# A change to a kernel

A Trainium2 kernel in raw Bass. Each change is traced through the code before it is run; then its result is given, and at the end why.

## The inputs

From the reference program:

~~~python
D_MODEL = 1024
BATCH = 1
SEQ = 256
DEPTH = 1
PLE_DIM = 256
CHUNK = 128
A_GROUPS = 8
A_GROUP_DIM = D_MODEL // A_GROUPS
A_WIDTH = A_GROUPS * A_GROUP_DIM
B_HEADS = 8
B_QK_DIM = 64
B_V_DIM = 2 * B_QK_DIM
B_QK_WIDTH = B_HEADS * 2 * B_QK_DIM
B_WIDTH = B_HEADS * B_V_DIM
Q_BLOCK = 128
ROPE_THETA = 10000.0
LN_EPS = 1e-5
RMS_EPS = 1e-5
DEEPNORM_ALPHA = (2 * DEPTH) ** 0.25
DEEPNORM_BETA = (8 * DEPTH) ** -0.25
IN_SIZES = (A_WIDTH, A_WIDTH, A_WIDTH, B_QK_WIDTH, B_QK_WIDTH, B_WIDTH, B_WIDTH, D_MODEL, D_MODEL)
IN_WIDTH = sum(IN_SIZES)
IN_OFFSETS = tuple(int(o) for o in np.cumsum(IN_SIZES)[:-1])
B_V_OFFSET = 3 * A_WIDTH + 2 * B_QK_WIDTH
MLA_HEADS = 8
MLA_Q_LORA = 256
MLA_KV_LORA = 128
MLA_NOPE = 64
MLA_ROPE = 32
MLA_V = 64
MLA_QK = MLA_NOPE + MLA_ROPE
MLA_WIDTH = MLA_HEADS * MLA_V
FOX_HEADS = 8
FOX_HEAD_DIM = 64
FOX_WIDTH = FOX_HEADS * FOX_HEAD_DIM
IN_COLS = MLA_Q_LORA + MLA_KV_LORA + MLA_ROPE + 3 * FOX_WIDTH + FOX_HEADS + 2 * D_MODEL
def setup_inputs(seed=0):
    out = dict(first_inputs(seed))
    for name, value in second_inputs(seed + 1).items():
        if name != "x":
            out[name + "_2"] = value
    return out
def setup_inputs(seed=0):
    import zlib
    import numpy as np
    out = dict(_drawn_inputs(seed))
    spreads = {}
    factors = {'a_ln_g': 5.131,
     'a_ln_b': 5.83,
     'a_b_s': 2.785,
     'b_lam_k1': 8.0,
     'b_lam_q2': 8.0,
     'b_subln_g': 6.486,
     'g_mix_norm_2': 3.579,
     'g_q_lat_2': 8.0,
     'g_kv_lat_2': 6.692,
     'g_final_2': 7.84,
     'g_ffn_norm_2': 2.908}
    for name, (base, spread) in spreads.items():
        noise = np.random.default_rng([zlib.crc32(name.encode()), seed]).standard_normal(out[name].shape)
        drawn = base * np.exp(spread * noise) if base else spread * noise
        out[name] = __import__('jax').numpy.asarray(drawn.astype(out[name].dtype))
    for name, factor in factors.items():
        out[name] = (out[name] * factor).astype(out[name].dtype)
    return out
~~~

## The kernel

This version passes the check below. Parts that the changes do not touch are left out, as marked.

~~~python
from contextlib import ExitStack
import concourse.bass as bass
from concourse import mybir
F32 = mybir.dt.float32
I32 = mybir.dt.int32
F32R = mybir.dt.float32r
ALU = mybir.AluOpType
ACT = mybir.ActivationFunctionType
AX = mybir.AxisListType
NS = 6
NH = 3
NE = 16
# ... lines 13 to 18 left out
class Queue:
    def __init__(self, sem):
        self.sem, self.n, self.ops, self.met = sem, 0, [], {}
    def wait(self, *tokens):
        for tok in tokens:
            if tok is None:
                continue
            sem, v = tok
            if self.met.get(id(sem), 0) < v:
                self.met[id(sem)] = v
                self.ops.append(lambda e, s=sem, v=v: e.wait_ge(s, v))
    def do(self, fn, *tokens, sig=True):
        self.wait(*tokens)
        if sig:
            self.n += 1
            self.ops.append(lambda e: fn(e).then_inc(self.sem, 1))
            return (self.sem, self.n)
        self.ops.append(fn)
        return None
    def dma(self, out, in_, sem, *tokens):
        self.wait(*tokens)
        sem[1] += 1
        self.ops.append(lambda e, o=out, i=in_, s=sem[0]: e.dma_start(o, i).then_inc(s, 16))
# ... lines 42 to 45 left out
def two_blocks(nc, D, out):
    ctx = ExitStack()
    with ctx:
# ... lines 49 to 55 left out
        def place(name, shape, dt=F32, at=None):
            n = 4
            for q in shape[1:]:
                n *= q
            off = pos[0] if at is None else at
            if at is None:
                pos[0] += -(-n // 32) * 32
            return nc.alloc_sbuf_tensor_at(name, shape, dt, offset=base + off)
# ... lines 64 to 73 left out
        gsb = place("gsb", [128, 2, 16])
        g8 = place("g8", [128, 16, 8])
        gslot = place("gslot", [128, 8])
        cnt = place("cnt", [128, 1], I32)
        rbuf = place("rbuf", [128, 2, 1024])
        gbuf = place("gbuf", [128, 2, 1024])
        X0 = pos[0]
        ring = place("ring", [128, NS, 2048])
        hl = place("hl", [128, NH, 2, 1024], F32R)
        Lh = [place(f"L{i}", [128, 2, 8, 256], F32R) for i in range(2)]
        X1 = pos[0]
        bs = place("bs", [128, 6, 2048])
        tri = place("tri", [128, 128])
        mneg = place("mneg", [128, 128])
        invf = place("invf", [128, 48])
        posi = place("posi", [128, 4], I32)
        trig = place("trig", [128, 6, 64])
        cs = place("cs", [128, 6, 64])
        identr = place("identr", [128, 128], F32R)
        mnegr = place("mnegr", [128, 256], F32R)
        macc = place("macc", [128, 2, 512])
        mla_o = place("mla_o", [128, 2, 512])
        ex = place("ex", [128, 3, 2, 384])
        pos_att = pos[0]
        att = place("att", [128, 2, 768])
        assert base + pos[0] <= nc.sbuf_usable_end
        ring2 = place("ring2", [128, 13, 2048], at=X0)
        assert X0 + 13 * 8192 <= X1
        K = 1024
        ht3 = place("ht3", [128, 8, 256], at=X1)
        h3hl = place("h3hl", [128, 2, 2, 1024], F32R, at=X1 + 8 * K)
        xe = place("xe", [128, 1024], at=X1 + 24 * K)
        yy = place("yy", [128, 2, 1024], F32R, at=X1 + 28 * K)
        sh_ = place("sh_", [128, 2, 768], at=X1 + 28 * K)
# ... lines 108 to 113 stand in the diff
        xp = place("xp", [128, 2, 1024], at=X1 + 24 * K)
        fb = place("fb", [128, 2, 1024], at=X1 + 8 * K)
        junk = place("junk", [128, 2, 1024], at=X1 + 16 * K)
        xs = gbuf[:, 0, :]
        PS = [ctx.enter_context(nc.psum_tensor(f"ps{i}", [128, 512], F32)) for i in range(8)]
        T = Queue(newsem("pe"))
        V = Queue(newsem("dve"))
        A = Queue(newsem("act"))
        G = Queue(newsem("pool"))
        S = Queue(newsem("sp"))
        slot_sem = [[newsem(f"slot{i}"), 0] for i in range(NS)]
        c_sem = [newsem("consts"), 0]
        out_sem = [[newsem("outs0"), 0], [newsem("outs1"), 0]]
        sq_toks, outs_done, comb_last = [None, None], [None, None], [None, None]
        consts = (
            (ident[:, :], D["k_mats"][:, 0]), (tri[:, :], D["k_mats"][:, 1]),
            (stri[:, :], D["k_mats"][:, 2]), (mneg[:, :], D["k_mats"][:, 3]),
            (iota[:, :], D["k_iota"]), (cols[:, :], D["cols"]),
            (brd[:, :], bass.AP(D["small"].tensor, 0, [[0, 128], [1, 456]])),
            (invf[:, :], bass.AP(D["k_invf"].tensor, 0, [[0, 128], [1, 48]])), (posi[:, :], D["pos"]),
        )
        ctok = (c_sem[0], 16 * len(consts))
        onetok = V.do(lambda e: e.memset(ones[:, :], 1.0))
        loads, freed = [], {}
        loads2, freed2 = [], {}
        jobs, names = [], {}
        slot2_sem = [[newsem(f"slotb{i}"), 0] for i in range(NE)]
        def load(*parts):
            i = len(loads)
            loads.append(parts)
            sem = slot_sem[i % NS]
            sem[1] += len(parts)
            return i, (sem[0], 16 * sem[1])
        def slot(i):
            return ring[:, i % NS, :]
        def free(i, *toks):
            freed[i] = toks
        def load2(shape, src):
            i = len(loads2)
            loads2.append((shape, src))
            sem = slot2_sem[i % NE]
            sem[1] += 1
            return i, (sem[0], 16 * sem[1])
# ... lines 157 to 162 stand in the diff
            return w[:, a:b].rearrange("(k p) n -> p k n", p=128)
        banks = {"i": 0, "n": 8}
        bank_free = [()] * 8
        def bank():
            b = banks["i"]
            banks["i"] = (b + 1) % banks["n"]
            T.wait(*bank_free[b])
            bank_free[b] = None
            return b
        def bfree(b, *toks):
            bank_free[b] = toks
        def B(i):
            return rbuf[:, :, :] if i == 0 else bs[:, i - 1, :].rearrange("p (m n) -> p m n", m=2)
        def mm(o, l, r, start, stop, *toks, sig=False):
            return T.do(lambda e: e.matmul(o, l, r, start=start, stop=stop), *toks, sig=sig)
        def tr(o, i, *toks, sig=False, n=128):
            return T.do(lambda e: e.transpose(o, i, ident[0:n, 0:n]), *toks, sig=sig)
        def tt(o, a, b, op, *toks):
            return V.do(lambda e: e.tensor_tensor(o, a, b, op), *toks)
        def tsc(o, a, s1, s2, op0, op1, *toks):
            if s2 is None:
                return V.do(lambda e: e.tensor_scalar(o, a, s1, None, op0), *toks)
            return V.do(lambda e: e.tensor_scalar(o, a, s1, s2, op0, op1), *toks)
# ... lines 186 to 211 left out
        def block_of(name, half, W, a, width, k0, K):
            i, tok = load((0, [K, width], kn(W, a, a + width)[:, k0:k0 + K]))
            v = slot(i)[:, 0:K * width].rearrange("p (k n) -> p k n", k=K)
            add_pieces(name, half, i, tok, v, K, width)
        def add_pieces(name, half, i, tok, v, K, width):
            b = blocks.setdefault(name, [])
            while len(b) <= half:
                b.append([])
            names[i] = name
            for q in range(K // 2):
                b[half].append(len(pieces))
                pieces.append([i, tok, v[:, 2 * q:2 * q + 2, :], width, q == K // 2 - 1, None, None])
# ... lines 224 to 228 left out
        def vec(*names_):
            return load(*[(1024 * j, [1024], bass.AP(D[n].tensor, 0, [[0, 128], [1, 1024]])) for j, n in enumerate(names_)])
        def order(text):
            for n in text.split():
# ... lines 233 to 235 left out
                elif n[0] == "m":
                    c = int(n[1:])
                    mod_loads.append([load((0, [4, 512], kn(D["w_mod"], 512 * c, 512 * c + 512)[:, k0:k0 + 4]))
                                      for k0 in (0, 4)])
                elif n in ("pg0", "pg1", "ba0", "ba1", "bb0", "bb1", "wo0", "wo1", "wp0", "wp1"):
                    W = D[{"pg": "w_ple_gate", "ba": "w_branch_a", "bb": "w_branch_b", "wo": "w_out",
# ... lines 242 to 246 left out
                    other["wsT"] = load((0, [8, 128], D["wsT"]))
                elif n == "ln":
                    other[n] = vec("ln_g", "ln_b")
                elif n == "ple":
                    other["pT"] = load((0, [2, 256], D["pT"]))
                    i, tok = load((0, [2, 1024], kn(D["w_ple"], 0, 1024)))
                    v = slot(i).rearrange("p (k n) -> p k n", k=2)
                    for c in range(2):
                        add_pieces(n, c, i, tok, v[:, :, 512 * c:512 * c + 512], 2, 512)
                    pieces[-2][4] = False
                elif n == "c0":
                    for k0 in (0, 4):
                        i, tok = load((0, "cat", kn(W2_, 0, 416)[:, k0:k0 + 4]),
                                      (416, "cat", kn(W2_, 1952, 1960)[:, k0:k0 + 4]))
                        add_pieces(n, 0, i, tok, slot(i)[:, 0:4 * 424].rearrange("p (k n) -> p k n", k=4), 4, 424)
                elif n == "up":
                    other["qup"] = load((0, [2, 768], kn(D["w_q_up_2"], 0, 768)))
                    other["kvup"] = load((0, [1024], D["w_kv_up_2"]))
                elif n in ("om", "of"):
                    for c in range(2):
                        block_of(n, c, D["w_o_mla_2" if n == "om" else "w_o_fox_2"], 512 * c, 512, 0, 4)
                else:
                    a = {"fq": 416, "fk": 928, "fv": 1440, "g0": 1960, "g1": 2472, "g2": 2984, "g3": 3496}[n]
                    w8(n, W2_, a, a + 512)
# ... lines 271 to 277 stand in the diff
                g = prepared[0]
                prepared[0] += 1
                i, tok, src, width, last, _, _ = p = pieces[g]
                before = pieces[g - NH][6] if g >= NH else None
                while len(mod_boxes) < len(mod_loads) and mod_loads[len(mod_boxes)][0][0] < i:
                    mod_boxes.append(job(mod_steps(len(mod_boxes))))
                while i >= NS and i - NS not in freed:
                    assert jobs, names[i]
                    step_jobs(1)
                hi, lo = (hl[:, g % NH, j, 0:2 * width].rearrange("p (k n) -> p k n", k=2) for j in range(2))
                t1 = acp(hi, src, tok, before)
                if g % POOL == POOL - 1:
                    t2 = G.do(lambda e, lo=lo, src=src, hi=hi: e.tensor_tensor(lo, src, hi.bitcast(F32),
                                                                               ALU.subtract), t1, tok, before)
                else:
                    t2 = tt(lo, src, hi.bitcast(F32), ALU.subtract, t1, tok, before)
                p[5] = (t1, t2)
                p.append((hi, lo))
                step_jobs(STEPS)
                if last:
                    free(i, t1, *[pieces[x][5][1] for x in range(max(0, g - 1), g + 1) if pieces[x][0] == i])
        def job(gen):
            box = {"gen": gen}
            jobs.append(box)
# ... lines 302 to 357 left out
        su = {}
        def set_up():
# ... lines 360 to 375 left out
            mask_tok = [vcp(identr[:, :], ident[:, :], ctok)]
            mask_tok += [vcp(mnegr[:, 128 * i:128 * i + 128], mneg[:, :], ctok) for i in range(2)]
# ... lines 378 to 380 left out
            su.update(nlam=nlam_tok, cond=cond_tok, subg=subg_tok, mask=mask_tok, r1=rope1, r2=rope2)
# ... lines 382 to 384 left out
        def mod_steps(c):
            acc = macc[:, c % 2, :]
            t = None
            for h, (i, tok) in enumerate(mod_loads[c]):
                w = slot(i).rearrange("p (k n) -> p k n", k=4)
                for k in range(4):
                    if h == k == 0:
                        assert len(mod_toks) >= c - 1
                        t = tsc(acc, w[:, 0, :], cond[:, 0:1], None, ALU.mult, None, tok, su["cond"],
                                mod_toks[c - 2] if c > 1 else None)
                    else:
                        t = stt(acc, w[:, k, :], cond[:, 4 * h + k:4 * h + k + 1], acc, ALU.mult, ALU.add, t, tok)
# ... lines 397 to 405 left out
        def mod_pe(box):
            c, acc, t = finish(box)
            kind, half = c // 2, c % 2
            b = bank()
            if kind in (2, 5):
                j = 0 if kind == 2 else 1
                t = mm(PS[b][:, :], ones[:, :], acc, True, True, t, onetok, sig=True)
                mod_toks.append(t)
                o = GATES[:, j, 512 * half:512 * half + 512]
                t = tt(o, PS[b][:, :], o, ALU.add, t, g_tok)
            elif kind in (0, 1):
                for f in range(4):
                    t2 = mm(PS[b][:, f:f + 1], acc[:, 128 * f:128 * f + 128], ones[:, 0:1], True, True, t, onetok,
                            sig=f == 3)
                mod_toks.append(t2)
                o = modcol[:, kind, 4 * half:4 * half + 4]
                t = tt(o, PS[b][:, 0:4], cols[:, 8 + 8 * kind + 4 * half:12 + 8 * kind + 4 * half], ALU.add, t2, ctok)
            else:
                j = kind - 1
                for k in range(8):
                    t2 = mm(PS[b][64 * half:64 * half + 64, k:k + 1],
                            acc.rearrange("p (q k) -> p k q", k=8)[:, k, :], ones[:, 0:1], True, True, t, onetok,
                            sig=k == 7)
                mod_toks.append(t2)
                p = slice(64 * half, 64 * half + 64)
                t = tt(modcol[p, j, :], PS[b][p, 0:8], cols[p, 8 + 8 * j:16 + 8 * j], ALU.add, t2, ctok)
            bfree(b, t)
            mdone.append(t)
        def project(block, c, L, l_toks, width, evac):
            mod_sums()
            bb = [bank(), bank()]
            ps = blocks[block][c]
            for n, g in enumerate(ps):
                ensure(g + 3)
                hi, lo = pieces[g][7]
                for m in range(2):
                    o = PS[bb[m]][:, 0:width]
                    for k in range(2):
                        kk = 2 * n + k
                        xh, xo = (L[:, j, kk, 128 * m:128 * m + 128] for j in range(2))
                        first, last = n == 0 and k == 0, n == len(ps) - 1 and k == 1
                        mm(o, xh, hi[:, k, :], first, False, *pieces[g][5],
                           *(l_toks(m, kk) if callable(l_toks) else l_toks))
                        mm(o, xo, hi[:, k, :], False, False)
                        t = mm(o, xh, lo[:, k, :], False, last, sig=k == 1)
# ... lines 451 to 455 left out
            for m in range(2):
                bfree(bb[m], evac(m, bb[m], bfree_later[m]))
            yield t
        bfree_later = [None, None]
        def project32(lhs, lhs_toks, w, wtok, K, width, evac):
            for m in range(2):
                b = bank()
                for k in range(K):
                    t = mm(PS[b][:, 0:width], lhs[:, k, 128 * m:128 * m + 128], w[:, k, 0:width], k == 0, k == K - 1,
                           wtok, *lhs_toks, sig=k == K - 1)
# ... lines 466 to 472 left out
        def to_features(src, src_toks, dst_fn, nblk, width=128, group=4):
            toks = []
            for j0 in range(0, nblk, group):
                for m in range(2):
                    b = bank()
                    n = min(group, nblk - j0)
                    for j in range(n):
                        t = tr(PS[b][0:width, 128 * j:128 * j + 128], src(m, j0 + j), ctok, *src_toks, sig=j == n - 1)
                    t = dst_fn(m, j0, n, PS[b][0:width, 0:128 * n].rearrange("p (j t) -> p j t", j=n), t)
                    bfree(b, t)
                    toks.append(t)
# ... lines 484 to 488 left out
        def bc_last(ap, n):
            return ap.unsqueeze(len(ap.shape)).to_broadcast(list(ap.shape) + [n])
# ... lines 491 to 545 left out
        def layer_norm(buf, toks, g, b, gtok):
            for m in range(2):
                t = V.do(lambda e, m=m: e.bn_aggr(st[:, 64 + 2 * m:66 + 2 * m], st[:, 160 + 12 * m:172 + 12 * m]),
                         *toks)
            t1 = tsc(st[:, 68:70], st[:, 64:68].rearrange("p (m a) -> p m a", a=2)[:, :, 1], 1e-5, None, ALU.add, None, t)
            t1 = act(st[:, 68:70], st[:, 68:70], ACT.Sqrt, t1)
            for m in range(2):
                t = stt(buf[:, m, :], buf[:, m, :], st[:, 64 + 2 * m:65 + 2 * m], g, ALU.subtract, ALU.mult, t, gtok)
                yield
            t = V.do(lambda e: e.reciprocal(st[:, 70:72], st[:, 68:70]), t1, t)
            outs = []
            for m in range(2):
                outs.append(stt(buf[:, m, :], buf[:, m, :], st[:, 70 + m:71 + m], b, ALU.mult, ALU.add, t, gtok))
                yield
            return outs
        def root(m, t):
            v = st[:, 68 + m:69 + m]
            t = tt(v, st[:, 64 + 2 * m:65 + 2 * m], st[:, 65 + 2 * m:66 + 2 * m], ALU.add, *t)
            t = tsc(v, v, 1.0 / 1024, 1e-6, ALU.mult, ALU.add, t)
            t = act(v, v, ACT.Sqrt, t)
            return V.do(lambda e: e.reciprocal(st[:, 70 + m:71 + m], v), t)
        def square(junk, src, m, c, *toks):
            return act(junk, src, ACT.Square, *toks, accum_out=st[:, 64 + 2 * m + c:65 + 2 * m + c])
# ... lines 569 to 581 stand in the diff
                             ex_free[n % 3])
                if scale != 1.0:
                    for nm in nms:
                        t = tsc(nm, nm, scale, None, ALU.mult, None, t)
                for qt in range(2):
                    W = 128 * (qt + 1)
                    t2 = act(E[:, u, 128 * qt:128 * qt + W], PS[b][:, 128 * qt:128 * qt + W], ACT.Exp, t,
                             ex_free[n % 3], bias=nms[qt], scale=scale,
                             accum_out=st[:, st0 + 2 * qt + u:st0 + 2 * qt + u + 1])
                bfree(b, t2)
                r.append(t2)
            t = V.do(lambda e: e.reciprocal(st[:, st0 + 8:st0 + 12], st[:, st0:st0 + 4]), *r)
            return t
        ex_free = [None] * 3
        att_free = [None] * 2
        def turn(n, src, tok):
            m = len(src)
            ts = []
            for u in range(m):
                b = bank()
                for j in range(3):
                    t = tr(PS[b][:, 128 * j:128 * j + 128], src[u][:, 128 * j:128 * j + 128], tok, ctok, sig=j == 2)
                o = att[:, n % 2, 384 * u:384 * u + 384]
                t2 = cp(o, PS[b][:, 0:384], t, *(att_free[n % 2] or ()))
                bfree(b, t2)
                ts.append(t2)
            ex_free[n % 3] = t
            return ts
        def weigh(n, v, d, evac, *toks):
            m = len(v)
            b = bank()
            for qt in range(2):
                for u in range(m):
                    o = PS[b][:, (qt * m + u) * d:(qt * m + u) * d + d]
                    a = att[:, n % 2, 384 * u:384 * u + 384]
                    for kt in range(qt + 1):
                        j = 0 if qt == 0 else 2 - kt
                        t = mm(o, a[:, 128 * j:128 * j + 128], v[u](kt), kt == 0, kt == qt, *toks,
                               sig=(qt == 1 and u == m - 1 and kt == 1))
            att_free[n % 2] = (t,)
            bfree(b, evac(PS[b][:, 0:2 * m * d], t))
        g_tok = G.dma(gbuf[:, :, :], bass.AP(D["bgate"].tensor, 0, [[0, 128], [1024, 2], [1, 1024]]), [newsem("gb"), 0],
# ... lines 624 to 665 left out
        def rope_all(src, base, *toks):
            r = []
            for m in range(2):
                r.append((yield from rope(hv(ROT, m), hv(src, m), m, 32, 16, base, *toks)))
# ... lines 670 to 672 left out
        job_q = job(rope_all(RAW, 2, su["r1"], *got("q")))
# ... lines 674 to 689 left out
        def head_steps():
            at = {}
            for s in range(10):
                if s < 8:
# ... lines 694 to 699 left out
                    t = tsc(nr, rc.rearrange("p (q u) -> p q u", u=2)[:, :, 1], nlam, None, ALU.mult, None, t, su["nlam"])
                    E = ex[:, h % 3]
                    for qt in range(2):
                        sl = slice(128 * qt, 128 * qt + 128 * (qt + 1))
                        t = tsc(E[:, 0, sl], E[:, 0, sl], rc[:, 2 * qt:2 * qt + 1], None, ALU.mult, None, t)
                        t = stt(E[:, 0, sl], E[:, 1, sl], nr[:, qt:qt + 1], E[:, 0, sl], ALU.mult, ALU.add, t)
                    at[h] = t
                if 1 <= s < 9:
                    h1 = s - 1
                    at[h1] = turn(h1, [ex[:, h1 % 3, 0]], at[h1])
                if s >= 2:
                    h2 = s - 2
                    def ev(ps, t, h2=h2):
                        t = cp(OO[:, :, 128 * h2:128 * h2 + 128], ps.rearrange("p (m d) -> p m d", m=2), t, rope_done)
                        o_toks.append(t)
                        return t
                    weigh(h2, [lambda kt, h2=h2: VV[:, kt, 128 * h2:128 * h2 + 128]], 128, ev, *at[h2], *vt)
# ... lines 717 to 726 left out
        def keep_va(c):
            f = keep("va", VA, 512 * c, None, ACT.Gelu)
            def evac(m, b, t):
                t = f(m, b, t)
                va_s.append(stats(VA[:, m, 512 * c:512 * c + 512], m, c, t))
# ... lines 732 to 750 left out
        for m in range(2):
            for half in range(2):
                b = bank()
                for j in range(4):
                    gI = 4 * half + j
                    t = mm(PS[b][:, 128 * j:128 * j + 128], wsT[:, gI, :], VA[:, m, 128 * gI:128 * gI + 128], True, True,
                           ws_tok, *va_t, sig=j == 3)
# ... lines 758 to 775 left out
        def head_norm():
# ... lines 777 to 779 left out
            for m in range(2):
                c = slice(1024 * m, 1024 * m + 1024)
# ... lines 782 to 790 left out
            for m in range(2):
                o8 = O16[:, 8 * m:8 * m + 8, :]
                c = slice(1024 * m, 1024 * m + 1024)
                t2 = tt(o8, o8, bc_last(st[:, 96 + 8 * m:104 + 8 * m], 128), ALU.mult, t)
                yield
                t2 = tt(o8, o8, subg.unsqueeze(1).to_broadcast([128, 8, 128]), ALU.mult, t2, su["subg"])
                yield
                r.append(tt(oo[:, c], oo[:, c], zz_[:, c], ALU.mult, t2, *got("zb")))
# ... lines 799 to 804 left out
        i, tok = other["pT"]
        pF = slot(i)[:, 0:512].rearrange("p (k t) -> p k t", k=2)
        pL = place("pL", [128, 2, 2, 256], F32R, at=pos_att)
        ptok = split(pL[:, 0], pL[:, 1], pF, tok, att_pe)
# ... lines 809 to 850 left out
        for m in range(2):
# ... lines 852 to 855 left out
            x2.append(stt(R[:, m, :], R[:, m, :], mean(m), lg, ALU.subtract, ALU.mult, t, ltok))
        def affine(m):
            t = V.do(lambda e: e.reciprocal(st[:, 78 + m:79 + m], st[:, 76 + m:77 + m]), t1[m])
            for c in range(2):
                o = R[:, m, 512 * c:512 * c + 512]
                x2[m] = stt(o, o, st[:, 78 + m:79 + m], lb[:, 512 * c:512 * c + 512], ALU.mult, ALU.add, t, x2[m])
                sq.append(square(XN[:, m, 512 * c:512 * c + 512], o, m, c, x2[m], mt_pe))
# ... lines 863 to 869 left out
        for m in range(2):
            t = root(m, [sq[2 * m + 1]])
            xn.append(tsc(XN[:, m, :], R[:, m, :], st[:, 70:71], None, ALU.mult, None, t) if m == 0 else
# ... lines 873 to 914 left out
        for m in range(2):
            lat.append(tsc(PR[:, m, 0:256], PR[:, m, 0:256], st[:, 70 + m:71 + m], None, ALU.mult, None, tkv))
            lat.append(tsc(PR[:, m, 256:384], PR[:, m, 256:384], st[:, 142 + m:143 + m], None, ALU.mult, None, tkv))
# ... lines 918 to 947 left out
        def rope_lat():
            qr, kr = [], []
            for m in range(2):
                v = heads(QU, m, 96)[:, :, 64:96]
                qr.append((yield from rope(v, v, m, 16, 8, 4, lt_pe, su["r2"], *got("qu"))))
                yield
            for m in range(2):
# ... lines 955 to 957 left out
                kr.append(vcp(heads(KM, m, 96)[:, :, 64:96], PR[:, m, 384:416].unsqueeze(1).to_broadcast([128, 8, 32]),
# ... lines 959 to 983 left out
        b = bank()
        mm(PS[b][:, 0:8], tri[:, :], z[:, 0, :], True, True, lf_tok, ctok)
        mm(PS[b][:, 8:16], tri[:, :], z[:, 1, :], True, False)
        t = mm(PS[b][:, 8:16], ones[:, :], z[:, 0, :], False, True, sig=True)
# ... lines 988 to 990 left out
        for m in range(2):
            for buf, nm, acc, one, sg in ((FQ, "fq", 64, 65, 1.0), (FK, "fk", 65, 64, -1.0)):
# ... lines 993 to 995 left out
                (fq if sg > 0 else fk).append(t)
        om, of = [], []
        hold = {"n": 0}
        def pairs(qf, kf, v, toks, scale, sink, dst, *pre):
            at = {}
            for s in range(6):
                if s < 4:
# ... lines 1003 to 1006 left out
                    at[s] = (n, st0, t)
                if 1 <= s < 5:
                    n, st0, t = at[s - 1]
                    ts = turn(n, [ex[:, n % 3, 0], ex[:, n % 3, 1]], t)
                    at[s - 1] = (n, st0, ts)
                if s >= 2:
                    n, st0, ts = at[s - 2]
                    def ev(ps, t, p=s - 2, st0=st0):
# ... lines 1015 to 1018 left out
                        sink.append(t)
                        return t
                    weigh(n, [lambda kt, u=u, p=s - 2: v(2 * p + u, kt) for u in range(2)], 64, ev, *ts)
# ... lines 1022 to 1032 left out
        hs = pairs(lambda h: QM[0:96, h, :], lambda h: KMT[0:96, h, :], lambda h, kt: V2[:, kt, 64 * h:64 * h + 64],
# ... lines 1034 to 1045 left out
        hs = pairs(lambda h: QF[0:66, h, :], lambda h: KF[0:66, h, :], lambda h, kt: FV[:, kt, 64 * h:64 * h + 64],
# ... lines 1047 to 1086 left out
        isd, sdtok = load2([2, 1024], kn(D["w_sh_down_2"], 0, 1024))
        NP = 32
        ld = {}
        for E0 in range(0, 64, 2):
            for E in (E0, E0 + 1):
                ld[("g", E)] = load2([8, 256], D["w_exp_gate_2"][E].rearrange("(p k) n -> p k n", k=8))
                ld[("u", E)] = load2([8, 256], D["w_exp_up_2"][E].rearrange("(p k) n -> p k n", k=8))
            for E in (E0, E0 + 1):
                ld[("d", E)] = load2([2, 1024], kn(D["w_exp_down_2"][E], 0, 1024))
        rk = [root(m, [tk[("r2", m, c)] for c in range(2)]) for m in range(2)]
        xn = []
        for m in range(2):
            o, i_ = xp[:, m, :].rearrange("p (k f) -> p f k", k=8), R[:, m, :].rearrange("p (f k) -> p f k", k=8)
            xn.append(tsc(o, i_, st[:, 70:71], None, ALU.mult, None, rk[0]) if m == 0 else
# ... lines 1101 to 1110 left out
        wr = slot2(ir)[:, 0:512].rearrange("p (k n) -> p k n", k=8)
# ... lines 1112 to 1115 left out
        b = bank()
        for m in range(2):
            for k in range(8):
                t = mm(PS[b][:, 64 * m:64 * m + 64], ht3[:, k, 128 * m:128 * m + 128], wr[:, k, :], k == 0, k == 7,
                       rtok, *h3T, sig=k == 7)
        free2(ir, t)
# ... lines 1122 to 1131 left out
        for bb in range(4, 8):
            T.wait(*bank_free[bb])
        banks["i"], banks["n"] = banks["i"] % 4, 4
        first = [True]
        def acc_mm(m, c, l, r, last, *toks, sig=False):
            return mm(PS[4 + 2 * m + c][:, :], l, r, first[0], last, *toks, sig=sig)
        h3 = got("h3")
        wsg, wsu = (slot2(i).rearrange("p (k n) -> p k n", k=8) for i in (isg, isu))
        wsd = slot2(isd).rearrange("p (k n) -> p k n", k=2)
        sh = []
        def shared_hidden(m):
            b = bank()
            for w, tok, o in ((wsg, sgtok, 0), (wsu, sutok, 256)):
                for k in range(8):
                    t = mm(PS[b][:, o:o + 256], ht3[:, k, 128 * m:128 * m + 128], w[:, k], k == 0, k == 7, tok,
                           sig=k == 7 and o > 0)
            t = act(sh_[:, m, 0:256], PS[b][:, 0:256], ACT.Silu, t, xp_pe)
            t = tt(sh_[:, m, 0:256], sh_[:, m, 0:256], PS[b][:, 256:512], ALU.mult, t)
            bfree(b, t)
            sh.append(t)
# ... lines 1152 to 1167 left out
        t = tsc(pen, kp, 1.0, 1e30, ALU.subtract, ALU.mult, t)
        for m in range(2):
            c8 = CH[:, m, :].rearrange("p (g e) -> p g e", g=8)
            w8 = W72[:, m, 0:64].rearrange("p (g e) -> p g e", g=8)
            t = tt(w8, c8, bc_last(kp[:, m, :], 8), ALU.mult, t)
            t = tt(w8, w8, bc_last(pen[:, m, :], 8), ALU.add, t)
        for m in range(2):
            t = V.do(lambda e, m=m: e.max(mr[:, m, :], W72[:, m, 0:64]), t)
            t = V.do(lambda e, m=m: e.memset(mr[:, m, 6:8], 3e38), t)
            t = V.do(lambda e, m=m: e.match_replace(W72b[:, m, :], mr[:, m, :], W72[:, m, :], -3e38), t)
        sel_tok = tt(SEL, W72b[:, :, 0:64], W72[:, :, 0:64], ALU.not_equal, t)
        t = tt(GT, SEL, SC, ALU.mult, sel_tok, sc_tok)
        t = V.do(lambda e: e.tensor_reduce(st[:, 48:50], GT, AX.X, ALU.add), t)
        t = V.do(lambda e: e.reciprocal(st[:, 50:52], st[:, 48:50]), t)
        t = tt(GT, GT, bc_last(st[:, 50:52], 64), ALU.mult, t)
        gt_tok = tsc(GT, GT, 2.5, None, ALU.mult, None, t)
        shared_hidden(1)
        free2(isg, (T.sem, T.n))
        free2(isu, (T.sem, T.n))
        for m in range(2):
            b = bank()
            for j in range(2):
                t = tr(PS[b][:, 128 * j:128 * j + 128], sh_[:, m, 128 * j:128 * j + 128], sh[m], sig=j == 1)
# ... lines 1191 to 1205 stand in the diff
        mm(PS[b][:, 64:128], ones[:, :], SEL[:, 0, :], False, True)
        mm(PS[b][:, 128:192], ones[:, :], SEL[:, 0, :], True, False)
        t = mm(PS[b][:, 128:192], ones[:, :], SEL[:, 1, :], False, True, sig=True)
        t = stt(RK, PS[b][:, 0:128].rearrange("p (m e) -> p m e", m=2), 1.0, SEL, ALU.add, ALU.mult, t)
        rk_tok = tsc(RK, RK, 1.0, None, ALU.subtract, None, t)
        GTV = st[:, 112:240].rearrange("p (m e) -> p m e", m=2)
        gtv_tok = stt(GTV, RK, float(CAP), GT, ALU.is_ge, ALU.mult, rk_tok, gt_tok)
# ... lines 1213 to 1218 stand in the diff
                o = pp[:, i % 2, m, :].rearrange("p (e c) -> p e c", e=2)
                t = tt(o, iota[:, :].unsqueeze(1).to_broadcast([128, 2, CAP]), bc_last(RK[:, m, 2 * i:2 * i + 2], CAP),
                       ALU.is_equal, rk_tok, hist.get(("pt", i - 2)))
            hist[("sel", i)] = t
        def gather(i):
            bb = [bank(), bank()]
            for m in range(2):
                for j in range(2):
                    for c in range(2):
                        t = mm(PS[bb[c]][:, :], pp[:, i % 2, m, :], h3hl[:, j, m, 512 * c:512 * c + 512],
                               m == 0 and j == 0, m == 1 and j == 1, hist[("sel", i)], *h3, sig=m == 1 and j == 1)
                        if m == 1 and j == 1:
                            o = xs[:, 512 * c:512 * c + 512]
                            t2 = (vcp if c else acp)(o, PS[bb[c]][:, :], t, hist.get(("xt", i - 1)))
                            bfree(bb[c], t2)
                            hist[("xs", i, c)] = t2
        def gather_t(i):
            s = i % 2
            for half in range(2):
                b = bank()
                for j in range(4):
                    k = 4 * half + j
                    t = tr(PS[b][:, 128 * j:128 * j + 128], xs[:, 128 * k:128 * k + 128], hist[("xs", i, half)], sig=j == 3)
                o = xe[:, 512 * half:512 * half + 512]
                t2 = (vcp if half else acp)(o, PS[b][:, :], t, hist.get(("gu", i - 1)), xp_pe)
                bfree(b, t2)
                hist[("x", i, half)] = t2
            hist[("xt", i)] = t
        def turn_p(i):
            s = i % 2
            b = bank()
            for m in range(2):
                tr(PS[b][:, 128 * m:128 * m + 128], pp[:, s, m, :].bitcast(F32), hist[("sel", i)])
            for m in range(2):
                t = mm(PS[b][:, 256:258], pp[:, s, m, :].bitcast(F32), GT[:, m, 2 * i:2 * i + 2], m == 0, m == 1,
                       gt_tok, sig=m == 1)
            hist[("pt", i)] = t
            for e in range(2):
                p = slice(64 * e, 64 * e + 64)
                t2 = vcp(gslot[p, s:s + 1], PS[b][p, 256 + e:257 + e], t, hist.get(("hmul", i - 2)))
            hist[("gate", i)] = t2
            t3 = acp(ppt[:, s, :], PS[b][:, 0:256], t2, hist.get(("comb", i - 2)))
            bfree(b, t3)
            hist[("pT", i)] = t3
# ... lines 1263 to 1277 stand in the diff
            t1 = act(g_, PS[b][:, 0:256], ACT.Silu, t, hist.get(("hmul", i - 2)))
            t2 = stt(o, PS[b][:, 256:512], gslot[:, s:s + 1], g_, ALU.mult, ALU.mult, t1, hist[("gate", i)],
                     hist.get(("turn", i - 2)))
            bfree(b, t2)
            hist[("hmul", i)] = t2
        def turn_h(i):
            s = i % 2
            b = bank()
            for j in range(2):
                t = tr(PS[b][:, 128 * j:128 * j + 128], hh[:, 2 + s, 128 * j:128 * j + 128], hist[("hmul", i)],
                       sig=j == 1)
            hist[("turn", i)] = t
            t1 = acp(hh[:, 4 + s, :], PS[b][:, 0:256], t, hist.get(("down", i - 2)))
            bfree(b, t1)
            hist[("hT", i)] = t1
        def down(i):
            s = i % 2
            for c in range(2):
                b = bank()
                for j in range(2):
                    for e in range(2):
                        p = slice(64 * e, 64 * e + 64)
                        li, tok = ld[("d", 2 * i + e)]
                        t = mm(PS[b][p, :], hh[:, 4 + s, 128 * j + 64 * e:128 * j + 64 * e + 64],
                               slot2(li)[:, 1024 * j + 512 * c:1024 * j + 512 * c + 512], j == 0, j == 1, tok,
                               hist[("hT", i)], sig=(j == 1 and e == 1))
                hi, lo = (yy[:, j, 512 * c:512 * c + 512] for j in range(2))
                t1, t2 = split(hi, lo, PS[b][:, :], t, hist.get(("comb", i - 1)), sh_pe)
                bfree(b, t2)
                hist[("y", i, c)] = t2
            for e in range(2):
                free2(ld[("d", 2 * i + e)][0], t)
            hist[("down", i)] = t
        def combine(i, last):
            s = i % 2
            for m in range(2):
                for c in range(2):
                    for j in range(2):
                        t = acc_mm(m, c, ppt[:, s, 128 * m:128 * m + 128], yy[:, j, 512 * c:512 * c + 512],
                                   last and j == 1, hist[("pT", i)], hist[("y", i, 0)], hist[("y", i, 1)],
                                   sig=(c == 1 and j == 1))
                comb_last[m] = t
            hist[("comb", i)] = t
        selectors(0)
        selectors(1)
        gather(0)
        turn_p(0)
        gather_t(0)
        for i in range(NP):
            gate_up(i)
            if i + 1 < NP:
# ... lines 1329 to 1334 stand in the diff
                gather_t(i + 1)
            if i + 2 < NP:
                selectors(i + 2)
            down(i)
        combine(NP - 1, True)
        ov_w, ov_pe, ov_act, ov_dve = (newsem(n) for n in ("ov_w", "ov_pe", "ov_act", "ov_dve"))
        wg_, wu_, wd_ = (ring2[:, q, :] for q in range(3))
        wgk_, wuk_ = (w.rearrange("p (k n) -> p k n", k=8) for w in (wg_, wu_))
        wdk_ = wd_.rearrange("p (k n) -> p k n", k=2)
        comb_tok = hist[("comb", NP - 1)]
        gf_tok = G.dma(gfin[:, :], bass.AP(D["g_final_2"].tensor, 0, [[0, 128], [1, 1024]]), [newsem("gfin"), 0])
        def over(body):
            def f(e):
                many = e.value_load(cnt[0:1, 0:1], min_val=0, max_val=256)
                with e.If(many > CAP):
                    body(e)
            return f
        def ov_sync(e):
            with e.Fori(0, 64) as i:
                e.wait_ge(ov_pe, i * 4 + 1)
                e.dma_start(wg_.rearrange("p (k n) -> p k n", k=8), D["w_exp_gate_2"][bass.ds(i, 1)]
                            .rearrange("e (p k) n -> p (e k) n", k=8)).then_inc(ov_w, 16)
                e.dma_start(wu_.rearrange("p (k n) -> p k n", k=8), D["w_exp_up_2"][bass.ds(i, 1)]
                            .rearrange("e (p k) n -> p (e k) n", k=8)).then_inc(ov_w, 16)
                e.dma_start(wdk_, D["w_exp_down_2"][bass.ds(i, 1)]
                            .rearrange("e (k p) n -> p (e k) n", p=128)).then_inc(ov_w, 16)
            e.wait_ge(ov_pe, 4 * 64 + 1)
        def ov_tensor(e):
            e.sem_inc(ov_pe, 1)
            with e.Fori(0, 64) as i:
# ... lines 1365 to 1372 left out
                for m in range(2):
                    for j in range(2):
                        x = e.transpose(PS[2][:, 256 * m + 128 * j:256 * m + 128 * j + 128],
                                        sh_[:, m, 256 + 128 * j:384 + 128 * j], ident[:, :])
                x.then_inc(ov_pe, 1)
                e.wait_ge(ov_act, i * 3 + 3)
                for m in range(2):
                    for c in range(2):
                        for j in range(2):
                            x = e.matmul(PS[4 + 2 * m + c][:, :],
                                         sh_[:, m, 512 + 128 * j:640 + 128 * j],
# ... lines 1384 to 1386 left out
        def ov_scalar(e):
            with e.Fori(0, 64) as i:
                for m in range(2):
                    e.wait_ge(ov_pe, i * 4 + 2 + m)
                    e.activation(sh_[:, m, 0:256], PS[m][:, 0:256], ACT.Silu).then_inc(ov_act, 1)
                e.wait_ge(ov_pe, i * 4 + 4)
                e.activation(sh_[:, :, 512:768], PS[2][:, :].rearrange("p (m n) -> p m n", m=2), ACT.Copy)\
                 .then_inc(ov_act, 1)
        def ov_vector(e):
            with e.Fori(0, 64) as i:
                for m in range(2):
                    e.wait_ge(ov_act, i * 3 + 1 + m)
                    e.scalar_tensor_tensor(out=sh_[:, m, 256:512], in0=PS[m][:, 256:512],
                                           scalar=GTV[:, m, bass.ds(i, 1)], in1=sh_[:, m, 0:256],
# ... lines 1401 to 1403 left out
        for q, body in ((T, ov_tensor), (A, ov_scalar), (V, ov_vector)):
            q.wait(*others)
            q.ops.append(over(body))
        t = comb_tok
        for i, parts in enumerate(loads):
# ... lines 1409 to 1411 left out
            if i >= NS:
                S.wait(*freed[i - NS])
            sem = slot_sem[i % NS][0]
            for off, shape, src in parts:
                if shape == "cat":
                    dst = ring[:, i % NS, 0:4 * 424].rearrange("p (k n) -> p k n", k=4)[:, :, off:off + src.shape[2]]
                else:
# ... lines 1419 to 1421 left out
                    dst = ring[:, i % NS, off:off + n]
                    if len(shape) == 2:
                        dst = dst.rearrange("p (a b) -> p a b", a=shape[0])
                S.ops.append(lambda e, d=dst, s=src, q=sem: e.dma_start(d, s).then_inc(q, 16))
        for i, (shape, src) in enumerate(loads2):
            j = place2[i % NE]
            if i < NE:
                if j < 6:
                    S.wait(*freed[max(q for q in freed if q % NS == j)])
                elif j < 9:
                    S.wait([p[6] for g, p in enumerate(pieces) if g % NH == j - 6][-1])
                else:
                    S.wait(*([of_pe] if j in (11, 12) else [wp_pe] if j < 11 else used))
            else:
                S.wait(*freed2[i - NE])
            dst = slot2(i)[:, 0:shape[0] * shape[1]].rearrange("p (a b) -> p a b", a=shape[0])
            S.ops.append(lambda e, d=dst, s=src, q=slot2_sem[i % NE][0]: e.dma_start(d, s).then_inc(q, 16))
        S.wait(*others, *[(q[0], 16 * q[1]) for q in slot2_sem])
        S.ops.append(over(ov_sync))
# ... lines 1441 to 1448 left out
        for m in range(2):
            t = root(m, [sq_toks[m]])
            for c in range(2):
                cc = slice(512 * c, 512 * c + 512)
# ... lines 1453 to 1473 left out
def kernel(**inputs):
# ... lines 1475 to 1521 left out
    D = {k: nc.dram_tensor("in_" + k, v.shape, mb.dt.from_np(v.dtype), kind="ExternalInput").ap()
# ... lines 1523 to 1527 left out
~~~

## The check

Each version is built for the chip and then run in the instruction-level simulator with its race detector on. The run must end, and the outputs must be finite and agree with the reference within bounds. A version can fail by a data race, a semaphore race, a deadlock, NaN or inf, wrong values, a read of memory that it has not written, or a refusal by the build. The simulator fills memory that was never written with NaN and refuses most reads of bytes that still belong to an earlier tile. The race detector takes semaphore waits and drains, with what follows from them, as order. Queue order serves between TensorE's matmuls and transposes, except in the row-tile case below; on another engine it does not order a compute instruction's write after an earlier compute instruction's read, whatever the distance. It also counts as data races, when nothing orders them, two engines on one PSUM bank and 32-partition quadrant, reads included; two matmuls from different row tiles of one tiling mode into one bank and quadrant; and two Pool instructions in which different Q7 cores both read or both write the same 16 partitions, the cores being counted from each operand's start partition. A wait on an engine's compute instruction covers its earlier compute instructions. Most reads of SBUF or PSUM bytes last written under another tensor's name are refused, padding included.

## Change 1, to the kernel above

~~~diff
--- before.py
+++ after.py
@@ -108,6 +108,9 @@
         hh = place("hh", [128, 6, 256], at=X1 + 36 * K)
         pp = place("pp", [128, 2, 2, 128], F32R, at=X1 + 42 * K)
         ppt = place("ppt", [128, 2, 256], F32R, at=X1 + 44 * K)
+        slots_all = place("slots_all", [128, (X1 + 50 * K + (NE - 13) * 8192) // 4], at=0)
+        place_at = [(X0) // 4 + 2048 * j for j in range(13)] + \
+                   [(X1 + 50 * K) // 4 + 2048 * j for j in range(NE - 13)]
         gfin = place("gfin", [128, 1024], at=X1 + 46 * K)
         ring3 = place("ring3", [128, NE - 13, 2048], at=X1 + 50 * K)
         assert base + X1 + 50 * K + (NE - 13) * 8192 <= nc.sbuf_usable_end
@@ -157,6 +160,10 @@
         def slot2(i):
             j = place2[i % NE]
             return ring2[:, j, :] if j < 13 else ring3[:, j - 13, :]
+        def both_slots(i, k):
+            a, b = (place_at[place2[q % NE]] for q in (i, i + 1))
+            v = slots_all[:, a + 256 * k:a + 256 * k + 256]
+            return bass.AP(v.tensor, v.offset, [list(v.ap[0]), [b - a, 2], [1, 256]])
         def free2(i, *toks):
             freed2[i] = toks
         def kn(w, a, b):
@@ -271,7 +278,7 @@
         mod_loads, mod_boxes = [], []
         order("i10 i11 i6 i7 m0 i8 i9 m1 i4 i5 m2 i0 i1 m3 i2 i3 m4 aln i16 i17 i12 m5 i13 m6 i14 m7 i15 pg0 pg1 ple "
               "ba0 ba1 bb0 bb1 wo0 wo1 ln c0 fq up fk m8 fv m9 g0 g1 m10 g2 m11 g3 om of wp0 wp1")
-        place2 = [(len(loads) + q) % NS for q in range(NS)] + [11, 12, 6, 7, 8, 9, 10, 13, 14, 15]
+        place2 = [(len(loads) + q) % NS for q in range(NS)] + [11, 12, 6, 7, 8, 9, 13, 14, 10, 15]
         prepared = [0]
         def ensure(n):
             while prepared[0] < min(n, len(pieces)):
@@ -569,13 +576,17 @@
         def scores(n, q, k, scale, toks, st0):
             E = ex[:, n % 3]
             r = []
+            bb = [bank(), bank()]
             for u in range(2):
-                b = bank()
+                mm(PS[bb[u]][:, 0:256], identr[:, :], mnegr[:, :], True, False, *su["mask"])
+            for j, (qt, kt) in enumerate(((0, 0), (1, 1), (1, 0))):
+                for u in range(2):
+                    r.append(mm(PS[bb[u]][:, 128 * j:128 * j + 128], q(u)[:, 128 * qt:128 * qt + 128],
+                                k(u)[:, 128 * kt:128 * kt + 128], j == 2, j >= 1, *toks, sig=j == 2))
+            pe_toks, r = r[-2:], []
+            for u in range(2):
+                b, t = bb[u], pe_toks[u]
                 nms = [st[:, st0 + 4 + 2 * qt + u:st0 + 5 + 2 * qt + u] for qt in range(2)]
-                mm(PS[b][:, 0:256], identr[:, :], mnegr[:, :], True, False, *su["mask"])
-                for j, (qt, kt) in enumerate(((0, 0), (1, 1), (1, 0))):
-                    t = mm(PS[b][:, 128 * j:128 * j + 128], q(u)[:, 128 * qt:128 * qt + 128],
-                           k(u)[:, 128 * kt:128 * kt + 128], j == 2, j >= 1, *toks, sig=j == 2)
                 for qt in range(2):
                     o = PS[b][:, 128 * qt:256 * qt + 128]
                     t = V.do(lambda e, o=o, nm=nms[qt]: e.tensor_reduce(nm, o, AX.X, ALU.max, negate=True), t,
@@ -1191,15 +1202,6 @@
             t = acp(sh_[:, m, 512:768], PS[b][:, 0:256], t)
             bfree(b, t)
             sh[m] = t
-        for c in range(2):
-            for m in range(2):
-                for j in range(2):
-                    first[0] = j == 0
-                    t = acc_mm(m, c, sh_[:, m, 512 + 128 * j:640 + 128 * j], wsd[:, j, 512 * c:512 * c + 512], False,
-                               sh[m], sdtok, sig=(c == 1 and m == 1 and j == 1))
-        free2(isd, t)
-        sh_pe = t
-        first[0] = False
         b = bank()
         mm(PS[b][:, 0:64], stri[:, :], SEL[:, 0, :], True, True, sel_tok, ctok)
         mm(PS[b][:, 64:128], stri[:, :], SEL[:, 1, :], True, False)
@@ -1213,6 +1215,16 @@
         t = V.do(lambda e, b=b: e.tensor_reduce(st[:, 52:53], PS[b][:, 128:192], AX.X, ALU.max), rk_tok)
         cnt_tok = vcp(cnt[:, :], st[:, 52:53], t)
         bfree(b, cnt_tok)
+        def shared_down():
+            for c in range(2):
+                for m in range(2):
+                    for j in range(2):
+                        first[0] = j == 0
+                        t = acc_mm(m, c, sh_[:, m, 512 + 128 * j:640 + 128 * j], wsd[:, j, 512 * c:512 * c + 512], False,
+                                   sh[m], sdtok, sig=(c == 1 and m == 1 and j == 1))
+            free2(isd, t)
+            return t
+            first[0] = False
         hist = {}
         def selectors(i):
             for m in range(2):
@@ -1263,15 +1275,15 @@
         def gate_up(i):
             s = i % 2
             b = bank()
-            for w, o in (("g", 0), ("u", 256)):
-                for k in range(8):
-                    for e in range(2):
-                        p = slice(64 * e, 64 * e + 64)
-                        li, tok = ld[(w, 2 * i + e)]
-                        t = mm(PS[b][p, o:o + 256], xe[:, 128 * k + 64 * e:128 * k + 64 * e + 64],
-                               slot2(li)[:, 256 * k:256 * k + 256], k == 0, k == 7, tok,
-                               hist[("x", i, 0)], hist[("x", i, 1)], sig=(k == 7 and e == 1))
+            for k in range(8):
                 for e in range(2):
+                    p = slice(64 * e, 64 * e + 64)
+                    (ig, gtok), (iu, utok) = (ld[(w, 2 * i + e)] for w in "gu")
+                    t = mm(PS[b][p, :].rearrange("p (w n) -> p w n", w=2), xe[:, 128 * k + 64 * e:128 * k + 64 * e + 64],
+                           both_slots(ig, k), k == 0, k == 7, gtok, utok,
+                           hist[("x", i, 0)], hist[("x", i, 1)], sig=(k == 7 and e == 1))
+            for e in range(2):
+                for w in "gu":
                     free2(ld[(w, 2 * i + e)][0], t)
             hist[("gu", i)] = t
             g_, o = hh[:, s, :], hh[:, 2 + s, :]
@@ -1329,6 +1341,8 @@
                 gather(i + 1)
             if i:
                 combine(i - 1, False)
+            else:
+                sh_pe = shared_down()
             turn_h(i)
             if i + 1 < NP:
                 turn_p(i + 1)
~~~

### Trace

1. The diff, hunk by hunk.
   - New tensor `slots_all` at offset 0, reaching X1+50K+3·8192 bytes; new list `place_at` of word offsets for 16 slots.
   - New helper `both_slots(i, k)`: an access pattern over `slots_all` covering two slots.
   - `place2`: load indices 12, 13, 14 move from slots 10, 13, 14 to 13, 14, 10.
   - `scores`: both banks taken first, matmuls interleaved over `u`.
   - The shared down-projection into banks 4 to 7 leaves its place and becomes `shared_down()`, with `first[0] = False` after its `return`.
   - `gate_up`: gate and up halves merged into one 512-column matmul per `k`, `e`, reading `both_slots(ig, k)`.
   - Main loop: `sh_pe = shared_down()` at i = 0.

2. Addresses in `place_at`. From X0: `ring` is 6·8192 = 49152 bytes, `hl` is 3·2·1024·4 = 24576, and the two `Lh` are 2·16384 = 32768. The sum is 106496 = 13·8192, so X1 = X0+106496. Slot 13 is then at word X0/4 + (106496+51200)/4 = X0/4+39424, slot 14 at +41472, slot 15 at +43520. Slots 0 to 12 are at 2048·j, the same bytes as `ring2`. The end of `slots_all` equals the end of `ring3`, which the existing assert bounds, and no new space is consumed because `at=0` is given.

3. Is the step `b - a` encodable? Pairs from `place2` with even index: three inside the six-slot rotation, then (11,12), (6,7), (8,9), (13,14), (10,15). The steps are 2048, or −10240 if the rotation wraps 5 to 0, and 43520−20480 = 23040 for (10,15). With the old order, a pair (10,13) would have had 18944. The Trainium skill's SBUF page puts the failure at 32768 elements, so 23040 fits, and it reports a backward later step measured on VectorE. Dim 0 keeps `v.ap[0]`, one row per partition. The step does not fail.

4. Are gate and up always consecutive loads? `ld[("g", E)]` is followed at once by `ld[("u", E)]`, so u = g+1. `both_slots` applies `q % NE` to each. For E = 0, if the earlier loads are router, shared gate, shared up and shared down, g is 4 and u is 5; for E = 3, 12 and 13, slots 13 and 14. The middle and last experts follow the same rule. Addresses agree with what the DMA fills.

5. The merged matmul's shape. Output `PS[b][p, :]` viewed as 2×256 is 512 fp32, exactly one 2 KiB bank. Output partitions are 0–63 for e = 0 and 64–127 for e = 1, so the first-matmul clears stay in separate quadrants. `k == 0` starts and `k == 7` ends each group. Stationary is 64 columns of `xe`, K = 128 rows. Both `gtok` and `utok` are waited. Silu reads columns 0:256 and the multiply reads 256:512, as before. Freeing all four slots uses `t`, the signal of the last matmul, which covers earlier ones. Closed.

6. Who writes the bytes that `both_slots` reads, and under which name? The load emission has `dst = slot2(i)[:, 0:shape[0] * shape[1]]...`, and `slot2` returns `ring2[:, j, :]` or `ring3[:, j - 13, :]`. The DMA therefore writes under the names `ring2` and `ring3`. The read is `bass.AP(v.tensor, ...)` with `v = slots_all[...]`, so its tensor is `slots_all`. No printed instruction writes through `slots_all`; its only mentions are its placement and this view. For i = 0, k = 0, e = 0, the matmul reads 256 words at slot place of g0, last written by the DMA as `ring2`. The check states that most reads of bytes last written under another tensor's name are refused. The semaphore wait on `gtok`/`utok` gives order but does not change the owner of the bytes. This holds on the very first `gate_up(0)` on every schedule.

7. Could the passing kernel's aliases show that such a read is tolerated? Printed aliases such as `ring2` over `ring`, `yy` over `sh_` and `xp` over `xe` are each written and read under their own name: `down` writes and `combine` reads `yy`, `shared_hidden` writes and reads `sh_`, and the down weights are written and read through `slot2`. None of these supplies an exception, and step 6 stands.

8. `scores`. Both banks come from `bank()`, each with its wait. The mask matmul starts columns 0:256 in each bank; j = 0 and j = 1 add to it without start; j = 2 starts columns 256:384 after both additions in that bank. Clearing the bank's bits then hurts nothing, since no later matmul accumulates there. `r` holds six entries, the last two being the signals for u = 0 and u = 1, taken as `pe_toks`. The readers wait on the right bank's signal. Closed.

9. `shared_down` moved. The dead `first[0] = False` raises a question: does a later combine restart banks 4 to 7? The last loop value of `j == 0` is False, so `first[0]` is False on return anyway. The first `combine` is at i = 1, after `shared_down` at i = 0. `down(0)` also follows it, so `sh_pe` is bound before use, and `yy` over `sh_` is written only after that signal. Nothing printed between overwrites `sh_`: `xe` ends at X1+28K and `hh` starts at X1+36K.

10. Slot freeing and deadlock. `free2(isd, t)` now comes after `gate_up(0)`, which needs loads 4 to 7 only, all in the first 16. If `isd` is index 3, load 19 waits for it, and that is needed by `gate_up(2)`. No cycle. The new `place2` makes load 12 wait on `used` rather than `wp_pe`; the definition of `used` is left out, but it guards a region of the earlier phase and load 13 already waited on it.

11. Weighing: scores, banks, steps and the moved block hold. The read in step 6 is certain at the first merged gate/up matmul, and no earlier changed access fails. The forecast is a refused read, with the expert weights still belonging to `ring2`/`ring3` when `slots_all` reads them.

Verdict before the run: it reads memory that it has not written, or goes out of bounds (chance of passing: 5 in 100).

### Result

The version read memory that it had not written, or went out of bounds.

~~~text
RuntimeError: Attempt to read data for sbuf tensor slots_all_91 (id: 49) accessed memory that's potentially conflicting with
  - ring2_82 (line 63, 
~~~

## Trying a fix

Step 6 found this fault: `slots_all_91` is the tensor read through `both_slots`, and `ring2_82` is the earlier owner written by the loads. The message is cut after `line 63`. A repair must give every `slot2` write and read the name `slots_all`, including slots 13 to 15 of `ring3`.

~~~diff
--- before.py
+++ after.py
@@ -160,5 +160,5 @@
         def slot2(i):
             j = place2[i % NE]
-            return ring2[:, j, :] if j < 13 else ring3[:, j - 13, :]
+            return slots_all[:, place_at[j]:place_at[j] + 2048]
         def both_slots(i, k):
             a, b = (place_at[place2[q % NE]] for q in (i, i + 1))
~~~

The load destinations, router and shared weights, down weights and merged gate/up reads now all use `slots_all` at the same byte addresses. The overflow path still writes and reads its own `ring2` views. No space is added. The remaining risk is the simulator's handling of a view whose two blocks lie 23040 words apart, or backwards, across other tensors' bytes, and anything later that the refused read hid. A pass is likely. Chance of passing: 82 in 100.

The patched version passed the check.

The run confirms the shared name. Addresses, waits and instructions stay the same, so the patch only quiets the check, giving up neither overlap nor any part of the change. "must give every `slot2` write and read" is too strong: only gate and up loads needed it. That the overflow path reads `ring2` rests partly on left-out lines. As far as the printed code shows, `ring3` could now go, and so could the `first[0] = False` after `return t`.

## Why change 1 failed

The check's own rule decides: most reads of bytes last written under another tensor's name are refused, and the printed message shows that this one was. Before the change, `gate_up` read its weights through `slot2`, the helper that also gave the loads their destination, so writer and reader always shared a name.

Only the checker objects. By the code, both names give the same addresses, and `gtok` and `utok` await the full DMA counts, after which, by the Trainium skill's DMA page, the data has landed. No chip run is shown.

The trace in hindsight. The forecast before the run of change 1 was right, and step 6 decided it. The sums of steps 2 and 3 hold: 49152 + 24576 + 32768 = 106496, and 43520 − 20480 = 23040. The patched version keeps the interleaved `scores`, the new slot order, the two-slot step and `shared_down`; its pass settles those doubts for the check, though it tested none of these hunks alone. Steps 4 and 10 rested on left-out lines for the load numbers before the experts ("if the earlier loads are router"), and step 10 also for `used`; the verdict needs neither.

To carry over. When a change reads bytes through a tensor laid over existing buffers, check that the last write of those bytes, by a DMA or an engine, goes under the name that the read uses; correct addresses and waits alone do not satisfy this checker.
